# A change to a kernel

A Trainium2 kernel in raw Bass. Each change is traced through the code before it is run; then its result is given, and at the end why.

## The inputs

From the reference program:

~~~python
D_MODEL = 1024
BATCH = 1
SEQ = 1024
DEPTH = 1
DEC_BATCH = 8
DEC_SEQ = 4
PAST_LEN = 2048
PAGE_SIZE = 128
A_HEADS = 8
A_HD = 64
A_W = A_HEADS * A_HD
A_LORA_W = 64
A_LORA_A = 64
A_LORA_G = 128
LNX_EPS = 64e-5
L2_EPS = 1e-24
B_GROUPS = 4
B_GW = 128
B_W = B_GROUPS * B_GW
POOL_WINDOWS = (2, 4, 8, 16)
POOL_BUF = 15
C_HEADS = 8
C_HD = 64
C_W = C_HEADS * C_HD
C_KV = 2
C_HPG = C_HEADS // C_KV
C_KVW = C_KV * C_HD
CMP_BLOCK = 64
N_SEL = 16
WINDOW = 512
Q_BLOCK = 128
FORCE_SCORE = 1e4
NEG = -1e30
N_BUCKETS = 32
MAX_DIST = 128
N_MEM = 256
M_HEADS = 4
M_HD = 128
M_W = M_HEADS * M_HD
D_FF = 4 * D_MODEL
RMS_EPS = 1e-6
OFF_R = 0
OFF_WL = OFF_R + A_W
OFF_K = OFF_WL + A_LORA_W
OFF_V = OFF_K + A_W
OFF_AL = OFF_V + A_W
OFF_GL = OFF_AL + A_LORA_A
A_COLS = OFF_GL + A_LORA_G
OFF_POOL = A_COLS
OFF_Q = OFF_POOL + B_W
OFF_KV = OFF_Q + C_W
OFF_CG = OFF_KV + 6 * C_KVW
OFF_MG = OFF_CG + 3 * C_HEADS
N_IN = OFF_MG + 3 * D_MODEL
~~~

The reference program's inputs, by name, type and shape:

~~~text
x_prompt: float32 [1, 1024, 1024]
x_sample: float32 [8, 4, 1024]
state_rwkv: float32 [1, 8, 8, 64, 64]
state_shift: float32 [1, 8, 1792]
state_pool: float32 [1, 8, 15, 512]
cache_cmp_k: float32 [1, 160, 128, 2, 64]
cache_cmp_v: float32 [1, 160, 128, 2, 64]
cache_slc_k: float32 [1, 160, 128, 2, 64]
cache_slc_v: float32 [1, 160, 128, 2, 64]
cache_win_k: float32 [1, 8, 512, 2, 64]
cache_win_v: float32 [1, 8, 512, 2, 64]
cache_mem_k: float32 [1, 8, 256, 4, 128]
cache_mem_v: float32 [1, 8, 256, 4, 128]
page_table: int32 [8, 16]
mem_prompt: float32 [1, 256, 1024]
rel_bias: float32 [32, 8]
norm_mix_g: float32 [1, 1024]
w_in: float32 [1, 1024, 6680]
shift_mu: float32 [1, 1792]
rwkv_w0: float32 [1, 512]
rwkv_w2: float32 [1, 64, 512]
rwkv_a0: float32 [1, 512]
rwkv_a2: float32 [1, 64, 512]
rwkv_g2: float32 [1, 128, 512]
rwkv_kk: float32 [1, 512]
rwkv_ka: float32 [1, 512]
rwkv_rk: float32 [1, 8, 64]
rwkv_lnx_g: float32 [1, 512]
rwkv_lnx_b: float32 [1, 512]
pool_w: float32 [1, 4, 128, 128]
pool_scale: float32 [1, 512]
nsa_q_g: float32 [1, 64]
nsa_k_g: float32 [1, 3, 64]
w_br_a: float32 [1, 512, 1024]
w_br_b: float32 [1, 512, 1024]
w_br_c: float32 [1, 512, 1024]
w_out: float32 [1, 1024, 1024]
norm_memx_g: float32 [1, 1024]
norm_mem_g: float32 [1, 1024]
w_mq: float32 [1, 1024, 512]
w_mk: float32 [1, 1024, 512]
w_mv: float32 [1, 1024, 512]
mem_q_g: float32 [1, 128]
mem_k_g: float32 [1, 128]
w_mo: float32 [1, 512, 1024]
norm_ffn_g: float32 [1, 1024]
w_ff1: float32 [1, 1024, 4096]
w_ff2: float32 [1, 4096, 1024]
~~~

## The kernel

This version passes the check below. Parts that the changes do not touch are left out, as marked.

~~~python
from contextlib import ExitStack
import numpy as np
import concourse.bass as bass
from concourse import mybir
class Shared:
    pass
F32 = mybir.dt.float32
I32 = mybir.dt.int32
F32R = mybir.dt.float32r
ALU = mybir.AluOpType
ACT = mybir.ActivationFunctionType
AX = mybir.AxisListType
P = 128
D = 1024
KD = D // P
# ... lines 16 to 18 left out
T = TP + TS
NC3 = 3
NW = T // NC3
# ... lines 22 to 36 left out
RMS_EPS = 1e-6
# ... lines 38 to 137 left out
    mv, mkT = region("fm_values", 0, [P, 2, 512]), region("fm_keys_turned", 4, [P, 4, 256])
    mh, ml = region("fm_high", 16, [P, KD, 256], F32R), region("fm_low", 24, [P, KD, 256], F32R)
    raw = region("fm_raw", 32, [P, 2, 4, 256])
    mrstd, kg, ss = region("fm_rstd", 56, [P, 256]), region("fm_gain", 57, [P, P]), region("fm_key_sums", 57.5, [P, 8])
    wh, wl = region("fm_w_high", 40, [P, 2, 4, 256], F32R), region("fm_w_low", 48, [P, 2, 4, 256], F32R)
    ctx = ExitStack()
    with ctx:
        sb = lambda name, shape: ctx.enter_context(nc.sbuf_tensor(name, shape, F32))
        xin, prow = nc.alloc_sbuf_tensor_at("xin", [P, 3, D], F32, offset=ahead.at), sb("prow", [NPAR, P])
        srow = nc.alloc_sbuf_tensor_at("srow", [DB, A_COLS], F32, offset=K.slab_at)
        sq, rstd = sb("fx_squares", [P, 2, KD, NW]), sb("fx_rstd", [P, 2, NW])
        block = ctx.enter_context(nc.Block())
        s_sheet, s_srow = K.sem("const_in"), K.sem("shift_rows_in")
        s_prow, s_x = K.sem("param_rows_in"), K.sems("x_in", 3)
        s_par, s_sh, s_parc = K.sem("params_turned"), K.sem("shift_turned"), K.sem("params_copied")
        s_xt, s_xa, s_xv, s_kept = K.sem("x_turned"), K.sem("x_copied_act"), K.sem("x_copied_dve"), K.sem("x_kept")
        s_sq, s_sum, s_var, s_root, s_nrm, s_hi, s_lo = (K.sem("fx_" + x) for x in (
            "squared", "summed", "mean", "root", "normed", "high", "low"))
# ... lines 156 to 158 left out
        s_w, s_wh, s_wl, s_p, s_ev = K.sems("fm_w_in", 2), K.sem("fm_w_high_set"), K.sem("fm_w_low_set"), K.sem("fm_piece"), K.sem("fm_taken")
        s_kg, s_kss, s_krt, s_k, s_kt, s_ktc = (K.sem("fm_" + x) for x in (
            "gain_in", "key_mean", "key_root", "key_normed", "key_turned", "key_copied"))
        s_out, s_scr = K.out_sem("mk_stored"), K.sem("fm_scratch_stored")
        ntok = lambda i: P if i < NTI else TS
        chunk = lambda c: slice(NW * c, NW * c + NW)
# ... lines 165 to 206 left out
        def _(e):
            kept = K.x_dram.rearrange("p (k n) -> p k n", k=KD)
            for i in range(NTI + 1):
                e.wait_ge(s_xa, i + 1)
                e.wait_ge(s_xv, i + 1)
                e.dma_start(kept[:, :, P * i:P * i + ntok(i)], K.xT[:, :, P * i:P * i + ntok(i)]).then_inc(s_kept, 16)
            e.wait_ge(s_kept, 16 * (NTI + 1))
# ... lines 214 to 238 left out
            def squares(c):
                e.wait_ge(s_xv, tiles_of(c))
                if c >= 2:
                    e.wait_ge(s_lo, c - 1)
                e.drain()
                e.activation(sq[:, c % 2, :, :], K.xT[:, :, chunk(c)], ACT.Square).then_inc(s_sq, 1)
            def root(c):
                e.wait_ge(s_var, c + 1)
                e.activation(rstd[:, c % 2, :], rstd[:, c % 2, :], ACT.Sqrt).then_inc(s_root, 1)
# ... lines 248 to 250 left out
            def weight_high(p):
                e.wait_ge(s_w[p % 2], 16 * (p // 2 + 1))
                if p >= 2:
                    e.wait_ge(s_p, p - 1)
                e.activation(wh[:, p % 2, :, :], raw[:, p % 2, :, :], ACT.Copy).then_inc(s_wh, 1)
            def take(u):
                e.wait_ge(s_p, 2 * u + 2)
                dst, b = (mk, mk, mv, mv)[u], pbank(u, 0)
                e.activation(dst[:, :, 256 * (u % 2):256 * (u % 2) + 256], K.ps[:, b:b + 2, 0:256], ACT.Copy).then_inc(s_ev, 1)
# ... lines 260 to 305 left out
            def sums(c):
                e.wait_ge(s_sq, c + 1)
                if c >= 2:
                    e.wait_ge(s_var, c - 1)
                for k in range(KD):
                    mm = e.matmul(K.ps[:, 4 + c % 2, 0:NW], K.c("ones"), sq[:, c % 2, k, :], start=k == 0, stop=k == KD - 1)
                mm.then_inc(s_sum, 1)
# ... lines 313 to 392 left out
            def weight_low(p):
                e.wait_ge(s_wh, p + 1)
                e.tensor_tensor(wl[:, p % 2, :, :], raw[:, p % 2, :, :], wh[:, p % 2, :, :].bitcast(F32), ALU.subtract).then_inc(s_wl, 1)
# ... lines 396 to 456 left out
def side_moves(block, K, name, moves):
    s_moved = K.sem(name + "_moved")
    @block.gpsimd
    def _(e):
        for dst, src in moves:
            e.dma_start(dst, src).then_inc(s_moved, 16)
        e.wait_ge(s_moved, 16 * len(moves))
def stage_rms(nc, K, name, src, hi, lo, gain, ntok, moves=()):
    nchunk = -(-ntok // NW)
    w = ntok // nchunk
    ctx = ExitStack()
    with ctx:
        sq = ctx.enter_context(nc.sbuf_tensor(name + "_sq", [P, 2, KD, w], F32))
        rstd = ctx.enter_context(nc.sbuf_tensor(name + "_rstd", [P, 2, w], F32))
        block = ctx.enter_context(nc.Block())
        s_sq, s_sum, s_nrm, s_hi = (K.sem(name + x) for x in ("_squared", "_summed", "_normed", "_high"))
        s_var, s_root, s_lo = K.sem(name + "_mean"), K.sem(name + "_root"), K.sem(name + "_low")
# ... lines 474 to 477 left out
            def squares(c):
                if c >= 2:
                    e.wait_ge(s_lo, c - 1)
                e.activation(sq[:, c % 2, :, :], src[:, :, w * c:w * c + w], ACT.Square).then_inc(s_sq, 1)
# ... lines 482 to 490 left out
        def _(e):
            for c in range(nchunk):
                e.wait_ge(s_sq, c + 1)
                if c >= 2:
                    e.wait_ge(s_var, c - 1)
                for k in range(KD):
                    mm = e.matmul(K.ps[:, c % 2, 0:w], K.c("ones"), sq[:, c % 2, k, :], start=k == 0, stop=k == KD - 1)
                mm.then_inc(s_sum, 1)
# ... lines 499 to 518 left out
        def _(e):
            for m in range(nblk):
                e.activation(hi[:, m, :], src[:, m, :], ACT.Copy).then_inc(s_hi, 1)
        @block.vector
        def _(e):
            for m in range(nblk):
                e.wait_ge(s_hi, m + 1)
                e.tensor_tensor(lo[:, m, :], src[:, m, :], hi[:, m, :].bitcast(F32), ALU.subtract)
NRAW = 3
NSPL = 2
# ... lines 529 to 531 left out
    R.raw = ctx.enter_context(nc.sbuf_tensor(tag + "_raw", [P, nraw, kb, P], F32))
    R.s_in = K.sems(tag + "_weights_in", nraw)
    return R
def weight_slots(nc, K, ctx, tag, kb, nraw=NRAW, ahead=None):
    W = Shared()
    R = ahead or raw_slots(nc, K, ctx, tag, kb, nraw)
    W.kb, W.nraw, W.raw, W.s_in = kb, R.nraw, R.raw, R.s_in
    W.pre = W.nraw if ahead else 0
    W.hi = ctx.enter_context(nc.sbuf_tensor(tag + "_high", [P, NSPL, kb, P], F32R))
    W.lo = ctx.enter_context(nc.sbuf_tensor(tag + "_low", [P, NSPL, kb, P], F32R))
    W.s_hi, W.s_lo, W.s_mm = K.sem(tag + "_weights_high"), K.sem(tag + "_weights_low"), K.sem(tag + "_product")
    return W
def load_block(e, W, m, pieces):
    if m >= W.nraw:
        e.wait_ge(W.s_lo, m - W.nraw + 1)
    at = 0
    for src in pieces:
        w = src.shape[1]
        e.dma_start(W.raw[:, m % W.nraw, :, at:at + w], src.rearrange("(k p) n -> p k n", p=P)).then_inc(W.s_in[m % W.nraw], 16)
        at += w
def high_block(e, W, m, landed, per=1):
    e.wait_ge(W.s_in[m % W.nraw], 16 * landed)
    if m >= NSPL:
        e.wait_ge(W.s_mm, per * (m - NSPL + 1))
    e.activation(W.hi[:, m % NSPL, :, :], W.raw[:, m % W.nraw, 0:W.kb, :], ACT.Copy).then_inc(W.s_hi, 1)
def low_block(e, W, m):
    e.wait_ge(W.s_hi, m + 1)
    e.tensor_tensor(W.lo[:, m % NSPL, :, :], W.raw[:, m % W.nraw, 0:W.kb, :], W.hi[:, m % NSPL, :, :].bitcast(F32),
                    ALU.subtract).then_inc(W.s_lo, 1)
# ... lines 561 to 570 left out
    ctx = ExitStack()
# ... lines 572 to 574 left out
        W = weight_slots(nc, K, ctx, tag, KD, ahead=ahead)
# ... lines 576 to 578 left out
        block = ctx.enter_context(nc.Block())
# ... lines 580 to 586 left out
        def _(e):
            for m in range(W.pre, count):
                load_block(e, W, m, [K.d["w_in"][0, :, c0:c0 + w] for c0, w in BLOCKS[first + m]])
            if shifted:
                e.dma_start(K.keep[:, :], K.d["keep"].partition_broadcast(P)).then_inc(s_keep, 16)
                e.wait_ge(s_keep, 16)
        @block.tensor
        def _(e):
            for m in range(count):
                e.wait_ge(W.s_lo, m + 1)
                if m >= 2:
                    e.wait_ge(s_raw, m - 1)
                product(e, K, W, m, xh, xl, 3 * (m % 2), range(KD)).then_inc(W.s_mm, 1)
# ... lines 600 to 649 left out
def stage_rwkv_prep(nc, K, xs, ld):
    KK, A, L = K.oA, K.oB, K.oC
    ctx = ExitStack()
    with ctx:
        w2 = ctx.enter_context(nc.sbuf_tensor("rw_w2a2", [P, 512], F32))
        sq = ctx.enter_context(nc.sbuf_tensor("rw_sq", [P, 2, T], F32))
        rt = ctx.enter_context(nc.sbuf_tensor("rw_root", [32 * NC3, NW], F32))
# ... lines 657 to 661 left out
        block = ctx.enter_context(nc.Block())
# ... lines 663 to 666 left out
        s_kk, s_sq, s_ss = K.sem("rw_kk_scaled"), K.sem("rw_kk_squared"), K.sem("rw_kk_summed")
# ... lines 668 to 758 left out
    ctx = ExitStack()
# ... lines 760 to 763 left out
        sb = lambda nm, sh: ctx.enter_context(nc.sbuf_tensor("sc" + tag + nm, sh, F32))
        D1, D2 = sb("D1", [P, 4, n]), sb("D2", [P, 4, n])
        EN = sb("EN", [P, 4, n])
        NB = min(2, nchunk)
# ... lines 768 to 785 left out
        block = ctx.enter_context(nc.Block())
        sem = lambda nm: K.sem(f"sc{tag}_{nm}")
# ... lines 788 to 791 left out
        s_mn, s_t1, s_t1c, s_z, s_x = sem("level_masked"), sem("level_half"), sem("level_half_copied"), sem("level_step"), sem("inverse_updated")
# ... lines 793 to 796 left out
        ps = K.ps
        bank = lambda h: 2 * (h % 2) + h // 4
# ... lines 799 to 1101 left out
    ctx = ExitStack()
    with ctx:
        sb = lambda nm, sh: ctx.enter_context(nc.sbuf_tensor("rs_" + nm, sh, F32))
# ... lines 1105 to 1113 left out
        block = ctx.enter_context(nc.Block())
        sem = lambda nm: K.sem("rs_" + nm)
# ... lines 1116 to 1122 left out
        ps = K.ps
        states = (S0, S1)
        heads = [(64 * (h % 2), h // 2) for h in range(8)]
# ... lines 1126 to 1420 left out
def stage_rwkv_states(nc, K, tag, S0, src, outs):
    nb = DB if tag == "S" else 1
    ctx = ExitStack()
    nm = f"st{tag}{'i' if src is not None else 'o'}"
    with ctx:
        rows = ctx.enter_context(nc.sbuf_tensor(nm + "rows", [64, nb, 8, 64], F32))
        low = ctx.enter_context(nc.sbuf_tensor(nm + "low", [64, nb, 8, 64], F32)) if outs is not None else None
        block = ctx.enter_context(nc.Block())
        s_in, s_t, s_c = K.sem(nm + "_in"), K.sem(nm + "_turned"), K.sem(nm + "_copied")
        s_low, s_out = K.sem(nm + "_lowered"), K.out_sem(nm + "_stored")
# ... lines 1431 to 1433 left out
            def _(e):
                e.dma_start(rows[:, :, :, :], src.rearrange("b h i j -> i b h j")).then_inc(s_in, 16)
# ... lines 1436 to 1445 left out
            def _(e):
                for b in range(nb):
                    e.wait_ge(s_t, b + 1)
                    for z in range(2):
                        e.tensor_copy(st4[64 * z:64 * z + 64, :, b, :],
                                      K.ps[0:64, b % 2, :].rearrange("p (c z d) -> p c z d", z=2, d=64)[:, :, z, :])
                    e.drain().then_inc(s_c, 1)
# ... lines 1453 to 1472 left out
            def _(e):
                e.wait_ge(s_c, nb)
                e.dma_start(outs.rearrange("b h i j -> i b h j"), rows[:, :, :, :]).then_inc(s_out, 16)
                e.wait_ge(s_out, 16)
def stage_rwkv_out(nc, K, xs, xs_at, moves, kv_raw):
    Y = K.oA
    ctx = ExitStack()
    with ctx:
        free_at = xs_at + 4 * B_WA * T
        g2 = nc.alloc_sbuf_tensor_at("ro_g2", [P, 512], F32, offset=free_at)
        spread = nc.alloc_sbuf_tensor_at("ro_to_channels", [32 * NC3, 4 * P], F32, offset=free_at + 2048)
        sq = ctx.enter_context(nc.sbuf_tensor("ro_sq", [P, 2, T], F32))
        rkk = ctx.enter_context(nc.sbuf_tensor("ro_rk", [P, 2, T], F32))
        rt = ctx.enter_context(nc.sbuf_tensor("ro_root", [32 * NC3, NW], F32))
        block = ctx.enter_context(nc.Block())
        s_w, s_sg, s_mean, s_cen, s_sq, s_rk, s_var, s_ve, s_rt, s_inv, s_bon, s_bonu, s_sp, s_spu, s_g = (K.sem("ro_" + x) for x in (
# ... lines 1489 to 1491 left out
        c3 = lambda ap: ap.rearrange("p (c n) -> p c n", c=NC3)
        bank = lambda z: K.ps[:, 3 * z:3 * z + 3, 0:NW]
        @block.sync
        def _(e):
            e.dma_start(g2[:, :], K.d["rwkv_g2"][0]).then_inc(s_w, 16)
            load_spread(e, K, spread, "H", s_w)
            for q in range(2):
                load_kv_piece(e, K, kv_raw, q, K.out_sem(f"kv_w_in{q}"))
# ... lines 1500 to 1510 left out
        def _(e):
            hs = K.c("headsum")
            def over(z, lhs, rhs):
# ... lines 1514 to 1542 left out
        def _(e):
            for c in range(4):
                e.wait_ge(s_mean, c + 1)
                e.scalar_tensor_tensor(c3(Y[:, c, :]), bank(c % 2), -1.0 / 64, c3(Y[:, c, :]), ALU.mult, ALU.add).then_inc(s_cen, 1)
# ... lines 1547 to 1552 left out
            e.wait_ge(s_var, 4)
            e.tensor_scalar(rt[:, :], K.ps[0:32 * NC3, 6, 0:NW], LNX_EPS, None, ALU.add).then_inc(s_ve, 1)
            for c in range(4):
                e.wait_ge(s_bon, c + 1)
                e.tensor_tensor(c3(xs[:, B_V + c, :]), c3(xs[:, B_V + c, :]), bank(1), ALU.mult).then_inc(s_bonu, 1)
                if c + 2 < 4:
                    bonus_terms(c + 2)
                if c == 0:
                    e.wait_ge(s_rt, 1)
                    e.reciprocal(rt[:, :], rt[:, :]).then_inc(s_inv, 1)
            for c in range(4):
                e.wait_ge(s_sp, c + 1)
                e.tensor_tensor(c3(Y[:, c, :]), c3(Y[:, c, :]), bank(0), ALU.mult).then_inc(s_spu, 1)
# ... lines 1566 to 1571 left out
                e.tensor_tensor(c3(Y[:, c, :]), c3(Y[:, c, :]), bank(1), ALU.mult).then_inc(s_spu, 1)
def stage_move(nc, K, name, moves):
    with nc.Block() as block:
        s_moved = K.sem(name)
        @block.gpsimd
        def _(e):
            for dst, src in moves:
                e.dma_start(dst, src).then_inc(s_moved, 16)
            e.wait_ge(s_moved, 16 * len(moves))
def head_map(K, heads):
    at = CCOL["tochan" + heads][0]
    return K.d["sheet"][0:8, at:at + 4 * P]
def load_spread(e, K, spread, heads, sem):
    for n in range(NC3):
        e.dma_start(spread[32 * n:32 * n + 8, :], head_map(K, heads)).then_inc(sem, 16)
def head_means(e, K, heads, c, sq, bank):
    for n in range(NC3):
        pick = K.c("blk")[:, 30 - 2 * c:62 - 2 * c] if heads == "H" else K.c("whole")[:, 3 - c:35 - c]
        mm = e.matmul(K.ps[32 * n:32 * n + 32, bank, 0:NW], pick, sq[:, NW * n:NW * n + NW],
                      start=c == 0, stop=c == 3)
    return mm
def head_spread(e, K, spread, c, rt, bank):
    for n in range(NC3):
# ... lines 1595 to 1601 stand in the diff
        rt = ctx.enter_context(nc.sbuf_tensor(name + "_root", [32 * NC3, NW], F32))
# ... lines 1603 to 1608 stand in the diff
        s_sq, s_sum, s_me, s_rt, s_inv, s_sp, s_used = (K.sem(f"{name}_{x}") for x in (
            "squared", "summed", "mean", "rooted", "inverted", "spread", "spread_used"))
        c3 = lambda ap: ap.rearrange("p (c n) -> p c n", c=NC3)
        @block.scalar
        def _(e):
            for c in range(4):
                if c >= 2:
                    e.wait_ge(s_sum, c - 1)
                e.activation(sq[:, c % 2, :], q[:, c, :], ACT.Square).then_inc(s_sq, 1)
            e.wait_ge(s_me, 1)
            e.activation(rt[:, :], rt[:, :], ACT.Sqrt).then_inc(s_rt, 1)
        @block.tensor
        def _(e):
            for c in range(4):
                e.wait_ge(s_sq, c + 1)
                head_means(e, K, heads, c, sq[:, c % 2, :], 6).then_inc(s_sum, 1)
# ... lines 1625 to 1631 left out
        def _(e):
            e.wait_ge(s_sum, 4)
# ... lines 1634 to 1636 left out
            e.reciprocal(rt[:, :], rt[:, :]).then_inc(s_inv, 1)
# ... lines 1638 to 1641 left out
def load_kv_piece(e, K, raw, q, sem):
# ... lines 1643 to 1646 left out
def stage_kv(nc, K, kvt, xh, xl, near, cb, b31, idx, raw, wh1, wl1, ahead, order):
    HW = KVG // 2
    ctx = ExitStack()
    with ctx:
# ... lines 1651 to 1653 left out
        block = ctx.enter_context(nc.Block())
        s_pg, s_bt = K.sem("kv_pages_in"), K.sem("kv_bias_tiles_in")
        s_in = [K.out_sem("kv_w_in0"), K.out_sem("kv_w_in1")]
        s_hi, s_lo, s_mm, s_cp = K.sem("kv_high"), K.sem("kv_low"), K.sem("kv_product"), K.sem("kv_copied")
# ... lines 1658 to 1699 left out
        def _(e):
            def high(q):
# ... lines 1702 to 1714 left out
        def _(e):
            for q in range(8):
                e.wait_ge(s_hi, q + 1)
                k = 2 * (q % 4)
                e.tensor_tensor(wl[q // 4][:, k:k + 2, :], raw[:, q % 2, :, :], wh[q // 4][:, k:k + 2, :].bitcast(F32), ALU.subtract).then_inc(s_lo, 1)
            e.wait_ge(s_pg, 16 * DB)
            e.tensor_scalar(idx[:, :], pages[:, :], 8.0, K.c("eighth"), ALU.mult, ALU.add)
def stage_projections(nc, K, qT, EP, ES, kvt, xh, xl, ahead):
    ctx = ExitStack()
    with ctx:
        sb = lambda nm, sh: ctx.enter_context(nc.sbuf_tensor("pp_" + nm, sh, F32))
        W = weight_slots(nc, K, ctx, "pp", KD, ahead=ahead)
# ... lines 1727 to 1729 left out
        run, runs = sb("sums", [P, 2, 15 + TP]), sb("sums_s", [P, 2, DB, 15 + DT])
        ksq = nc.alloc_sbuf_tensor_at("pp_kv_sq", [P, 2, 8, 2, 64], F32, offset=tmp_at)
        block = ctx.enter_context(nc.Block())
        sem = lambda nm: K.sem("pp_" + nm)
        s_in, s_g, s_t, s_tc = sem("pool_in"), sem("kv_gain_in"), sem("state_turned"), sem("state_copied")
        s_v, s_r, s_k = sem("kv_mean"), sem("kv_rooted"), sem("kv_normed")
        s_raw, s_ext, s_d, s_z, s_w = sem("taken"), sem("extended"), sem("differences"), sem("mapped"), sem("scaled")
        s_out, s_rows = K.out_sem("kv_stored"), K.out_sem("kv_rows_stored")
        names = ("cmp_k", "cmp_v", "slc_k", "slc_v", "win_k", "win_v")
        K.kv_stores = 6 + 4 + 2
# ... lines 1740 to 1744 left out
        def _(e):
# ... lines 1746 to 1752 left out
            for z, nm in enumerate(names):
                lo = NTI - 4 if z >= 4 else 0
# ... lines 1755 to 1758 left out
        def _(e):
            e.wait_ge(s_k, 1)
            for z in (4, 5):
                for b in range(DB):
                    e.dma_start(K.d["s_" + names[z]][0, b, 512 - DT:512].rearrange("t g d -> t (g d)"),
                                kvt[DT * b:DT * b + DT, NTI, P * z:P * z + P]).then_inc(s_rows, 16)
        @block.tensor
        def _(e):
            ident = K.c("ident")
            def block_product(m):
                e.wait_ge(W.s_lo, m + 1)
                if m >= 2:
                    e.wait_ge(s_raw, m - 1)
                product(e, K, W, m, xh, xl, 3 * (m % 2), range(KD)).then_inc(W.s_mm, 1)
# ... lines 1773 to 1801 left out
        def _(e):
            def take(m):
# ... lines 1804 to 1814 left out
            def scaled(g):
# ... lines 1816 to 1902 left out
def stage_nsa_keys(nc, K, qT, kvt, kcd, vc, kh, kl, ksn, kwn, near, nearT, cb, b31, va, vbd, EP, ES, tail):
    scale = 0.125
    ctx = ExitStack()
    with ctx:
        sb = lambda nm, sh: ctx.enter_context(nc.sbuf_tensor("nk_" + nm, sh, F32))
        kc, sq, rt = sb("kc", [P, 16]), sb("sq", [P, 16]), sb("rt", [P, 16])
        qsq, qrt, spread = sb("q_sq", [P, 2, T]), sb("q_root", [32 * NC3, NW]), sb("q_to_channels", [32 * NC3, 4 * P])
        block = ctx.enter_context(nc.Block())
        s_t, s_c, s_new, s_m, s_sq, s_s, s_v, s_r = (K.sem("nk_" + x) for x in (
            "turned", "copied", "new_turned", "means", "squared", "summed", "mean_sq", "rooted"))
# ... lines 1913 to 1919 left out
        K.tail_stores = 2 * len(pieces) + 1
        c3 = lambda ap: ap.rearrange("p (c n) -> p c n", c=NC3)
        qbank = lambda c: 4 if c % 2 == 0 else 0
        @block.sync
        def _(e):
            load_spread(e, K, spread, "H", s_map)
            e.wait_ge(s_tc, 1)
            for b, at, c0, w in pieces:
                e.dma_start(K.d["p_state_shift"][0, :, c0:c0 + w], tail[14:15, b, at:at + w]).then_inc(s_tout, 16)
            for b, at, c0, w in pieces:
                e.dma_start(K.d["s_state_shift"][0, :, c0:c0 + w], tail[15 + DT - 1:TAIL:DT, b, at:at + w]).then_inc(s_tout, 16)
# ... lines 1931 to 2113 left out
    ctx = ExitStack()
    with ctx:
        sb = lambda nm, sh, d=F32: ctx.enter_context(nc.sbuf_tensor("np_" + nm, sh, d))
# ... lines 2117 to 2125 left out
        block = ctx.enter_context(nc.Block())
# ... lines 2127 to 2428 left out
        def _(e):
            e.wait_ge(K.out_sem("kv_stored"), 16 * K.kv_stores)
            e.wait_ge(K.out_sem("tail_stored"), 16 * K.tail_stores)
            e.wait_ge(K.out_sem("kv_rows_stored"), 16 * 2 * DB)
            e.wait_ge(K.out_sem("pool_rows_stored"), 16 * (1 + DB))
SS, SWN, SCM = PAST + DT, 512 + DT, 32
SROW = SS + SWN + SCM
def stage_sample_rows(nc, K, kvt, qT, Qbd, bias, grow, vnew):
    with nc.sbuf_tensor("sr_gates", [TS, 24], F32) as gates, nc.Block() as block:
# ... lines 2438 to 2440 left out
        def _(e):
            v = K.bvec.tensor
            for t in range(DT):
                r = slice(t, P, DT)
                e.dma_start(bias[r, 0:SS], bass.AP(tensor=v, offset=REV - PAST - t, ap=[[0, 4], [BVL, 8], [1, SS]])).then_inc(s_b, 16)
                e.dma_start(bias[r, SS:SS + SWN], bass.AP(tensor=v, offset=REV - 512 - t, ap=[[0, 4], [BVL, 8], [1, SWN]])).then_inc(s_b, 16)
# ... lines 2447 to 2476 left out
    ctx = ExitStack()
    with ctx:
        sb = lambda nm, sh: ctx.enter_context(nc.sbuf_tensor("ss_" + nm, sh, F32))
        ck, cv, sk = (sb(x, [P, 2, SLOTS * P]) for x in ("ck", "cv", "sk"))
        kc, sq, rt = sb("kc", [P, SCM]), sb("sq", [P, SCM]), sb("rt", [P, SCM])
        block = ctx.enter_context(nc.Block())
        s_c, s_k, s_wk = (K.sems("ss_" + x, 2) for x in ("means_in", "keys_in", "window_in"))
        s_t, s_tc = K.sem("ss_turned"), K.sem("ss_turned_copied")
        s_m, s_mc, s_sq, s_sm, s_v, s_r, s_kc = (K.sem("ss_" + x) for x in (
            "means", "means_copied", "squared", "summed", "mean_sq", "rooted", "block_keys"))
# ... lines 2487 to 2501 left out
        def _(e):
            for b in range(DB):
                if b >= 2:
                    e.wait_ge(s_t, NTG * (b - 1))
                e.dma_start(wk[:, b % 2, :, :], K.d["cache_win_k"][0, b].rearrange("(i p) g d -> p i (g d)", p=P)).then_inc(s_wk[b % 2], 16)
# ... lines 2507 to 2614 left out
def stage_sample_softmax(nc, K, S, coef, grow, moves):
    ctx = ExitStack()
    with ctx:
        sb = lambda nm, sh: ctx.enter_context(nc.sbuf_tensor("sx_" + nm, sh, F32))
# ... lines 2619 to 2621 left out
        block = ctx.enter_context(nc.Block())
        s_mx, s_ex, s_pc, s_sc = K.sem("sx_max"), K.sem("sx_exps"), K.sem("sx_block_probs"), K.sem("sx_block_scores")
        RNG = ((0, SS), (SS, SS + SWN), (SS + SWN, SROW))
        OUT = -3e30
        @block.sync
        def _(e):
            for dst, src in moves:
                e.dma_start(dst.bitcast(F32), src.bitcast(F32)).then_inc(K.out_sem("xn_again"), 16)
        @block.vector
        def _(e):
            for q in range(2):
                e.tensor_tensor(S[:, q, SS:SS + 4], S[:, q, SS:SS + 4], K.c("edgeS"), ALU.add)
                e.drain()
                for z in (2, 1):
                    lo, hi = RNG[z]
# ... lines 2637 to 2667 left out
        def _(e):
            for q in range(2):
                for n, z in enumerate((2, 1, 0)):
                    lo, hi = RNG[z]
                    e.wait_ge(s_mx, 3 * q + n + 1)
                    e.activation(S[:, q, lo:hi], S[:, q, lo:hi], ACT.Exp, bias=nm[:, q, z:z + 1], accum_out=sm[:, q, z:z + 1])
                    e.drain().then_inc(s_ex, 1)
        @block.tensor
        def _(e):
            for q in range(2):
                e.wait_ge(s_pc, q + 1)
                e.matmul(K.ps[:, q, 0:SCM], K.c("heads4"), pc[:, :], start=True, stop=True).then_inc(s_sc, 1)
def stage_sample_values(nc, K, S, coef, vcb, vnew, idx, spare):
    ctx = ExitStack()
    NB4 = 20
    with ctx:
        sb = lambda nm, sh: ctx.enter_context(nc.sbuf_tensor("sv_" + nm, sh, F32))
        sv = sb("v", [P, 3, SLOTS * P])
        low = lambda nm, sh, at: nc.alloc_sbuf_tensor_at("sv_" + nm, sh, F32, offset=spare + 4 * at)
# ... lines 2687 to 2689 left out
        block = ctx.enter_context(nc.Block())
# ... lines 2691 to 2694 left out
        def _(e):
            for b in range(DB):
                if b >= 3:
                    e.wait_ge(s_used, b - 2)
                gather(e, sv[:, b % 3, :], K.d["cache_slc_v"], idx, b).then_inc(s_pgs[b % 3], 16)
        @block.sync
        def _(e):
            for b in range(DB):
                if b >= 2:
                    e.wait_ge(s_used, b - 1)
                e.dma_start(wv[:, b % 2, :, :], K.d["cache_win_v"][0, b].rearrange("(i p) g d -> p i (g d)", p=P)).then_inc(s_wv[b % 2], 16)
# ... lines 2706 to 2774 left out
def stage_merge(nc, K, h, xh, xl, spare):
    names = ("w_br_a", "w_br_b", "w_br_c")
    srcs = (K.oA, K.oB, K.oC)
    ctx = ExitStack()
    with ctx:
        W = weight_slots(nc, K, ctx, "me", KD, 2)
        wb = ctx.enter_context(nc.sbuf_tensor("me_branch_w", [P, 2, 4, P], F32))
        sg, tmp = spare[:, 0:2, :], spare[:, 2, :]
        block = ctx.enter_context(nc.Block())
# ... lines 2784 to 2823 left out
        def _(e):
            c3 = lambda ap: ap.rearrange("p (c n) -> p c n", c=NC3)
            low_block(e, W, 0)
            low_block(e, W, 1)
            for u in range(NU):
# ... lines 2829 to 2834 left out
                e.tensor_tensor(c3(dst), c3(sg[:, u % 2, :]), K.ps[:, 3:6, 0:NW], ALU.mult).then_inc(s_h, 1)
# ... lines 2836 to 2839 left out
def stage_product(nc, K, tag, w, kb, nblk, rh, rl, dst, add):
    ctx = ExitStack()
    with ctx:
        W = weight_slots(nc, K, ctx, tag, kb)
        block = ctx.enter_context(nc.Block())
        s_out = K.sem(tag + "_taken")
        c3 = lambda ap: ap.rearrange("p (c n) -> p c n", c=NC3)
        bank = lambda m: K.ps[:, 3 * (m % 2):3 * (m % 2) + 3, 0:NW]
        @block.sync
        def _(e):
            for m in range(nblk):
                load_block(e, W, m, [w(m)])
        @block.tensor
        def _(e):
            for m in range(nblk):
                e.wait_ge(W.s_lo, m + 1)
                if m >= 2:
                    e.wait_ge(s_out, m - 1)
                product(e, K, W, m, rh, rl, 3 * (m % 2), range(kb)).then_inc(W.s_mm, 1)
        @block.scalar
        def _(e):
            for m in range(nblk):
                high_block(e, W, m, m // NRAW + 1)
        @block.vector
        def _(e):
            low_block(e, W, 0)
            low_block(e, W, 1)
            for m in range(nblk):
                e.wait_ge(W.s_mm, m + 1)
                if add:
                    e.tensor_tensor(c3(dst[:, m, :]), c3(dst[:, m, :]), bank(m), ALU.add).then_inc(s_out, 1)
                else:
# ... lines 2872 to 2930 stand in the diff
    RING = GB + 1
    units = [("up", j) for j in range(GB)]
    for g in range(NG):
        up = [("up", GB * (g + 1) + j) for j in range(GB)] if g + 1 < NG else []
        units += up[:1] + [("down", g, q) for q in range(KD // 2)] + up[1:]
    NU = len(units)
    done = []
    for un in units:
        done.append((done[-1] if done else 0) + (1 if un[0] == "up" else 2))
    kinds = [un[0] for un in units for _ in range(1 if un[0] == "up" else 2)]
    ctx = ExitStack()
    with ctx:
        W = weight_slots(nc, K, ctx, "ff", KD)
        hh = ctx.enter_context(nc.sbuf_tensor("ff_hidden_high", [P, RING, T], F32R))
        hl = ctx.enter_context(nc.sbuf_tensor("ff_hidden_low", [P, RING, T], F32R))
        act = ctx.enter_context(nc.sbuf_tensor("ff_act", [P, 2, T], F32))
        block = ctx.enter_context(nc.Block())
        s_hh, s_hl, s_read_up, s_read_down = (K.sem("ff_" + x) for x in (
            "hidden_high", "hidden_low", "up_read", "down_read"))
        c3 = lambda ap: ap.rearrange("p (c n) -> p c n", c=NC3)
        bank = lambda n: K.ps[:, 3 * (n % 2):3 * (n % 2) + 3, 0:NW]
        @block.sync
        def _(e):
            for u, un in enumerate(units):
# ... lines 2955 to 2957 left out
                if u >= NRAW:
                    e.wait_ge(W.s_lo, u - NRAW + 1)
                src = K.d["w_ff2"][0][GB * P * un[1]:GB * P * (un[1] + 1), 2 * P * un[2]:2 * P * un[2] + 2 * P]
                e.dma_start(W.raw[:, u % NRAW, :, :].rearrange("p (k z) n -> p k (z n)", z=2),
                            src.rearrange("(k p) n -> p k n", p=P)).then_inc(W.s_in[u % NRAW], 16)
        @block.tensor
        def _(e):
            def bank_free(n):
                if n >= 2:
                    e.wait_ge(s_read_up if kinds[n - 2] == "up" else s_read_down, kinds[:n - 1].count(kinds[n - 2]))
            n = 0
            for u, un in enumerate(units):
                e.wait_ge(W.s_lo, u + 1)
                if un[0] == "up":
                    bank_free(n)
                    mm = product(e, K, W, u, xh, xl, 3 * (n % 2), range(KD))
                    mm.then_inc(W.s_mm, 1)
# ... lines 2975 to 2977 left out
                e.wait_ge(s_hl, GB * (g + 1))
# ... lines 2979 to 3028 left out
def stage_mem_prompt(nc, K, q, mkT, mv, o):
# ... lines 3030 to 3101 left out
def stage_mem_sample(nc, K, q, o):
# ... lines 3103 to 3201 left out
def stage_store(nc, K, x):
    ctx = ExitStack()
    with ctx:
# ... lines 3205 to 3207 left out
        s_out = [K.out_sem(f"so_stored{z}") for z in range(3)]
# ... lines 3209 to 3219 left out
        def _(e):
            for i in range(NTI + 1):
                n = P if i < NTI else TS
                e.wait_ge(s_t, i + 1)
                if i >= 3:
                    e.wait_ge(s_out[i % 3], 16 * (i // 3))
                e.activation(rows[0:n, i % 3, 0:512], K.ps[0:n, 2 * (i % 2), :], ACT.Copy).then_inc(s_a, 1)
        @block.vector
        def _(e):
            for i in range(NTI + 1):
                n = P if i < NTI else TS
                e.wait_ge(s_t, i + 1)
                if i >= 3:
                    e.wait_ge(s_out[i % 3], 16 * (i // 3))
                e.tensor_copy(rows[0:n, i % 3, 512:1024], K.ps[0:n, 2 * (i % 2) + 1, :]).then_inc(s_v, 1)
# ... lines 3235 to 3248 left out
        def _(e):
            e.memset(tile[:, :, :], 0.0)
def build(nc, aps):
    with ExitStack() as ctx:
# ... lines 3253 to 3257 left out
        def sem(name):
            K.live.append(nc.alloc_semaphore(name))
            return K.live[-1]
# ... lines 3261 to 3279 left out
        def on_slab(name, at, blocks, dtype=F32):
            return nc.alloc_sbuf_tensor_at(name, [P, blocks, T], dtype, offset=slab + at * T * 4)
        K.slab_at = slab
        K.oA, K.oB, K.oC = (on_slab(n, 4 * z, 4) for z, n in enumerate(("oA", "oB", "oC")))
        K.x_dram = nc.dram_tensor("x_channel_major", (P, KD * T), F32).ap()
        K.xh_dram = nc.dram_tensor("xn_high", (P, KD * T), F32R).ap()
        K.xl_dram = nc.dram_tensor("xn_low", (P, KD * T), F32R).ap()
        K.mkT_dram = nc.dram_tensor("mem_keys_turned", (P, 4 * 256), F32).ap()
        K.mv_dram = nc.dram_tensor("mem_values", (P, 2 * 512), F32).ap()
# ... lines 3289 to 3302 left out
        with nc.sbuf_tensor("xs", [P, NSHIFT, T], F32) as xs:
            xh, xl = on_slab("xn_h", 0, KD, F32R), on_slab("xn_l", KD, KD, F32R)
            ld = on_slab("ld", 12, 4)
            with ExitStack() as c0:
                ahead = raw_slots(nc, K, c0, "pj", KD, NRAW)
                with nc.sbuf_tensor("xT", [P, KD, T], F32) as K.xT:
# ... lines 3309 to 3313 left out
            with nc.sbuf_tensor("stP", [P, 4, 64], F32) as stP:
# ... lines 3315 to 3317 left out
            with nc.sbuf_tensor("stS", [P, 4, DB, 64], F32) as stS:
# ... lines 3319 to 3323 left out
        with ExitStack() as c1:
            s1 = lambda name, shape: c1.enter_context(nc.sbuf_tensor(name, shape, F32))
# ... lines 3326 to 3329 left out
            near, cb = s1("near", [P, 8, 2 * P]), s1("cb", [P, 8, 30])
            idx = c1.enter_context(nc.sbuf_tensor("s_page_rows", [P, DB], mybir.dt.uint32))
            with ExitStack() as c2:
                sc = lambda name, shape: c2.enter_context(nc.sbuf_tensor(name, shape, F32))
                order = [B_POOL + g for g in range(4)] + [B_Q + c for c in range(4)]
                with ExitStack() as c3:
                    ahead = raw_slots(nc, K, c3, "pp", KD, 2)
                    stage_kv(nc, K, kvt, xh2, xl2, near, cb, b31, idx, kv_raw, kv_high1, kv_low1, ahead, order)
# ... lines 3338 to 3340 left out
                kh, kl = (c2.enter_context(nc.sbuf_tensor(n, [P, 2, 2, TP], F32R)) for n in ("keys_high", "keys_low"))
                nearT, va, vbd = sc("near_turned", [P, 2, 8, P]), sc("values_ones", [P, 2, NTI, 2, 65]), sc("vc_by_head", [P, 512])
                stage_nsa_keys(nc, K, qT, kvt, kcd, vc, kh, kl, ksn, kwn, near, nearT, cb, b31, va, vbd, EP, ES, tail)
                stage_nsa_prompt(nc, K, qT, kvt, kcd, va, vbd, kh, kl, near, nearT, cb)
            reuse_semaphores()
            with ExitStack() as c2:
                sc = lambda name, shape: c2.enter_context(nc.sbuf_tensor(name, shape, F32))
                Ssc = sc("s_scores", [P, 2, SROW])
                coef, grow = sc("s_coef", [P, 2, 3]), sc("s_gates", [P, 2, 3])
                vnew, vcb = sc("s_vnew", [DT, DB, 2, P]), sc("s_vcb", [SCM, DB, P])
                Qbd = nc.alloc_sbuf_tensor_at("s_qbd", [P, DB, 32], F32, offset=near_at)
                wk = nc.alloc_sbuf_tensor_at("s_window_keys", [P, 2, 4, P], F32, offset=near_at + DB * 32 * 4)
                with nc.sbuf_tensor("s_bias", [P, SROW], F32) as bias:
                    stage_sample_rows(nc, K, kvt, qT, Qbd, bias, grow, vnew)
                    KT = nc.alloc_sbuf_tensor_at("s_keys_turned", [P, SS + SWN], F32, offset=slab + 12 * T * 4)
                    stage_sample_scores(nc, K, Qbd, bias, Ssc, vcb, ksn, kwn, idx, KT, wk)
                stage_sample_softmax(nc, K, Ssc, coef, grow, ((flat(xh3), K.xh_dram), (flat(xl3), K.xl_dram)))
                stage_sample_values(nc, K, Ssc, coef, vcb, vnew, idx, slab + 12 * T * 4)
# ... lines 3359 to 3377 stand in the diff
        reuse_semaphores()
        xh, xl = on_slab("xf_h", 0, KD, F32R), on_slab("xf_l", KD, KD, F32R)
        stage_rms(nc, K, "ffn", x, xh, xl, "norm_ffn_g", T)
        stage_ffn(nc, K, xh, xl, x)
        stage_store(nc, K, x)
_INS = ["x_prompt", "x_sample", "state_rwkv", "state_shift", "state_pool", "cache_cmp_k", "cache_cmp_v", "cache_slc_k",
        "cache_slc_v", "cache_win_k", "cache_win_v", "cache_mem_k", "cache_mem_v", "page_table", "mem_prompt", "rel_bias",
        "norm_mix_g", "w_in", "shift_mu", "rwkv_w0", "rwkv_w2", "rwkv_a0", "rwkv_a2", "rwkv_g2", "rwkv_kk", "rwkv_ka",
        "rwkv_rk", "rwkv_lnx_g", "rwkv_lnx_b", "pool_w", "pool_scale", "nsa_q_g", "nsa_k_g", "w_br_a", "w_br_b", "w_br_c",
        "w_out", "norm_memx_g", "norm_mem_g", "w_mq", "w_mk", "w_mv", "mem_q_g", "mem_k_g", "w_mo", "norm_ffn_g",
        "w_ff1", "w_ff2"]
_OUTS = [("y_prompt", (1, TP, D)), ("y_sample", (DB, DT, D)),
# ... lines 3390 to 3416 left out
~~~

## The check

Each version is built for the chip and then run in the instruction-level simulator with its race detector on. The run must end, and the outputs must be finite and agree with the reference within bounds. A version can fail by a data race, a semaphore race, a deadlock, NaN or inf, wrong values, a read of memory that it has not written, or a refusal by the build. The simulator fills memory that was never written with NaN and refuses most reads of bytes that still belong to an earlier tile.

## Change 1, to the kernel above

~~~diff
--- before.py
+++ after.py
@@ -1595,7 +1595,7 @@
         mm = e.matmul(K.ps[:, bank + n, 0:NW], spread[32 * n:32 * n + 8, P * c:P * c + P], rt[32 * n:32 * n + 8, :],
                       start=True, stop=True)
     return mm
-def stage_head_rms(nc, K, name, q, heads, width, gain, scale):
+def stage_head_rms(nc, K, name, q, heads, width, gain, scale, moves):
     ctx = ExitStack()
     with ctx:
         sq = ctx.enter_context(nc.sbuf_tensor(name + "_sq", [P, 2, T], F32))
@@ -1603,6 +1603,7 @@
         spread = ctx.enter_context(nc.sbuf_tensor(name + "_to_channels", [32 * NC3, 4 * P], F32))
         block = ctx.enter_context(nc.Block())
         s_map = K.sem(name + "_map_in")
+        side_moves(block, K, name, moves)
         @block.sync
         def _(e):
             load_spread(e, K, spread, heads, s_map)
@@ -2872,59 +2873,190 @@
                     e.tensor_copy(c3(dst[:, m, :]), bank(m)).then_inc(s_out, 1)
                 if m + 2 < nblk:
                     low_block(e, W, m + 2)
-def stage_merged_out(nc, K, w, h, hh, hl, x):
-    ctx = ExitStack()
-    with ctx:
-        W = weight_slots(nc, K, ctx, "wo", KD)
-        block = ctx.enter_context(nc.Block())
-        s_hh, s_hl, s_out = K.sem("wo_merged_high"), K.sem("wo_merged_low"), K.sem("wo_taken")
-        s_x = K.sems("wo_x_in", KD)
-        c3 = lambda ap: ap.rearrange("p (c n) -> p c n", c=NC3)
-        bank = lambda m: K.ps[:, 3 * (m % 2):3 * (m % 2) + 3, 0:NW]
+def stage_merged_query(nc, K, w, wq, h, hh, hl, x, q, h_at, free_at):
+    slot_bytes = 2 * KD * P * 4
+    raw = nc.alloc_sbuf_tensor_at("mw_raw", [P, NRAW, KD, P], F32, offset=free_at)
+    near = nc.alloc_sbuf_tensor_at("mw_slots", [P, 6, 2, KD, P], F32R, offset=free_at + NRAW * KD * P * 4)
+    over = nc.alloc_sbuf_tensor_at("mw_slots_over_h", [P, 2, 2, KD, P], F32R, offset=h_at)
+    sq = nc.alloc_sbuf_tensor_at("mw_squares", [P, KD, NW], F32, offset=h_at + 2 * slot_bytes + 512)
+    rstd = nc.alloc_sbuf_tensor_at("mw_rstd", [P, 2, NW], F32, offset=h_at + 2 * slot_bytes + 512 + KD * NW * 4)
+    NB = KD + 4
+    with nc.Block() as block:
+        s_hh, s_hl, s_x = K.sem("mw_merged_high"), K.sem("mw_merged_low"), K.sems("mw_x_in", NC3)
+        s_in, s_wh, s_wl = K.sems("mw_weights_in", NRAW), K.sem("mw_weights_high"), K.sem("mw_weights_low")
+        s_mm, s_out = K.sem("mw_product"), K.sem("mw_taken")
+        s_sq, s_sum, s_var, s_root, s_nrm, s_xh, s_xl = (K.sem("mw_" + n) for n in (
+            "squared", "summed", "mean", "root", "normed", "high", "low"))
+        chunk = lambda c: slice(NW * c, NW * c + NW)
+        slot = lambda j: near[:, j % KD, :, :, :] if j % KD < 6 else over[:, j % KD - 6, :, :, :]
+        bank = lambda n: K.ps[:, n % 4, 0:NW]
+        count = lambda c, m: KD * c + m + 1
+        qcount = lambda c, m: KD * NC3 + 4 * c + m + 1
         @block.sync
         def _(e):
+            for j in range(NB):
+                if j >= NRAW:
+                    e.wait_ge(s_wl, j - NRAW + 1)
+                src = w(j) if j < KD else wq(j - KD)
+                e.dma_start(raw[:, j % NRAW, :, :], src.rearrange("(k p) n -> p k n", p=P)).then_inc(s_in[j % NRAW], 16)
+        @block.gpsimd
+        def _(e):
+            kept = K.x_dram.rearrange("p (k n) -> p k n", k=KD)
+            for c in range(NC3):
+                if c:
+                    e.wait_ge(s_wl, 3 * c)
+                e.dma_start(x[:, :, chunk(c)], kept[:, :, chunk(c)]).then_inc(s_x[c], 16)
+        @block.tensor
+        def _(e):
+            def block_product(j, c, n):
+                o = bank(n)
+                if n >= 4:
+                    e.wait_ge(s_out, n - 3)
+                for k in range(KD):
+                    e.matmul(o, slot(j)[:, 0, k, :], hh[:, k, chunk(c)], start=k == 0, stop=False)
+                    e.matmul(o, slot(j)[:, 0, k, :], hl[:, k, chunk(c)], start=False, stop=False)
+                    mm = e.matmul(o, slot(j)[:, 1, k, :], hh[:, k, chunk(c)], start=False, stop=k == KD - 1)
+                mm.then_inc(s_mm, 1)
+            def sums(c):
+                e.wait_ge(s_sq, c + 1)
+                for k in range(KD):
+                    mm = e.matmul(K.ps[:, 4 + c % 2, 0:NW], K.c("ones"), sq[:, k, :], start=k == 0, stop=k == KD - 1)
+                mm.then_inc(s_sum, 1)
+            for c in range(NC3):
+                e.wait_ge(s_hl, c + 1)
+                for m in range(KD):
+                    if c == 0:
+                        e.wait_ge(s_wl, m + 1)
+                    block_product(m, c, KD * c + m)
+                    if c and m == 1:
+                        sums(c - 1)
+            for c in range(NC3):
+                e.wait_ge(s_xl, c + 1)
+                for m in range(4):
+                    if c == 0:
+                        e.wait_ge(s_wl, KD + m + 1)
+                    block_product(KD + m, c, KD * NC3 + 4 * c + m)
+                    if c == 0 and m == 1:
+                        sums(2)
+        @block.scalar
+        def _(e):
+            def merged_high(c):
+                e.activation(hh[:, :, chunk(c)], h[:, :, chunk(c)], ACT.Copy).then_inc(s_hh, 1)
+            def weight_high(j):
+                e.wait_ge(s_in[j % NRAW], 16 * (j // NRAW + 1))
+                if j in (6, 7):
+                    e.wait_ge(s_hl, NC3)
+                if j >= KD:
+                    e.wait_ge(s_mm, count(2, j - KD))
+                e.activation(slot(j)[:, 0, :, :], raw[:, j % NRAW, :, :], ACT.Copy).then_inc(s_wh, 1)
+            def squares(c):
+                e.wait_ge(s_out, count(c, KD - 1))
+                e.wait_ge(s_hl, NC3)
+                if c:
+                    e.wait_ge(s_xl, c)
+                e.activation(sq[:, :, :], x[:, :, chunk(c)], ACT.Square).then_inc(s_sq, 1)
+            def root(c):
+                e.wait_ge(s_var, c + 1)
+                e.activation(rstd[:, c % 2, :], rstd[:, c % 2, :], ACT.Sqrt).then_inc(s_root, 1)
+            def norm_high(c):
+                e.wait_ge(s_nrm, c + 1)
+                e.wait_ge(s_mm, count(c, KD - 1))
+                e.activation(hh[:, :, chunk(c)], sq[:, :, :], ACT.Copy).then_inc(s_xh, 1)
+            merged_high(0)
+            weight_high(0)
+            weight_high(1)
+            merged_high(1)
+            weight_high(2)
+            merged_high(2)
+            for j in range(3, KD):
+                weight_high(j)
+            squares(0)
+            root(0)
+            norm_high(0)
+            squares(1)
+            root(1)
+            weight_high(KD)
+            norm_high(1)
+            for j in range(KD + 1, NB):
+                weight_high(j)
+            squares(2)
+            root(2)
+            norm_high(2)
+        @block.vector
+        def _(e):
+            def merged_low(c):
+                e.wait_ge(s_hh, c + 1)
+                e.tensor_tensor(hl[:, :, chunk(c)], h[:, :, chunk(c)], hh[:, :, chunk(c)].bitcast(F32), ALU.subtract).then_inc(s_hl, 1)
+            def weight_low(j):
+                e.wait_ge(s_wh, j + 1)
+                e.tensor_tensor(slot(j)[:, 1, :, :], raw[:, j % NRAW, :, :], slot(j)[:, 0, :, :].bitcast(F32), ALU.subtract).then_inc(s_wl, 1)
+            def add(c, m):
+                e.wait_ge(s_mm, count(c, m))
+                if m == 0:
+                    e.wait_ge(s_x[c], 16)
+                e.tensor_tensor(x[:, m, chunk(c)], x[:, m, chunk(c)], bank(KD * c + m), ALU.add).then_inc(s_out, 1)
+            def take(c, m):
+                e.wait_ge(s_mm, qcount(c, m))
+                e.tensor_copy(q[:, m, chunk(c)], bank(KD * NC3 + 4 * c + m)).then_inc(s_out, 1)
+            def variance(c):
+                e.wait_ge(s_sum, c + 1)
+                e.tensor_scalar(rstd[:, c % 2, :], K.ps[:, 4 + c % 2, 0:NW], 1.0 / D, RMS_EPS, ALU.mult, ALU.add).then_inc(s_var, 1)
+            def inverse(c):
+                e.wait_ge(s_root, c + 1)
+                e.reciprocal(rstd[:, c % 2, :], rstd[:, c % 2, :])
+                e.drain()
+            def scaled(c, k0):
+                for k in range(k0, k0 + 4):
+                    e.scalar_tensor_tensor(sq[:, k, :], x[:, k, chunk(c)], K.p("norm_memx_g", k), rstd[:, c % 2, :], ALU.mult, ALU.mult)
+                if k0:
+                    e.drain().then_inc(s_nrm, 1)
+            def norm_low(c):
+                e.wait_ge(s_xh, c + 1)
+                e.tensor_tensor(hl[:, :, chunk(c)], sq[:, :, :], hh[:, :, chunk(c)].bitcast(F32), ALU.subtract).then_inc(s_xl, 1)
+            merged_low(0)
+            weight_low(0)
+            weight_low(1)
+            merged_low(1)
+            weight_low(2)
+            merged_low(2)
             for m in range(KD):
-                load_block(e, W, m, [w(m)])
-        @block.gpsimd
-        def _(e):
-            for m in range(KD):
-                e.dma_start(x[:, m, :], K.x_dram[:, T * m:T * m + T]).then_inc(s_x[m], 16)
-        @block.tensor
-        def _(e):
-            for m in range(KD):
-                e.wait_ge(W.s_lo, m + 1)
-                if m >= 2:
-                    e.wait_ge(s_out, m - 1)
-                for c in range(NC3):
-                    o, n = K.ps[:, 3 * (m % 2) + c, 0:NW], slice(NW * c, NW * c + NW)
-                    for k in range(KD):
-                        if m == 0 and c == 0:
-                            e.wait_ge(s_hl, k + 1)
-                        e.matmul(o, W.hi[:, m % NSPL, k, :], hh[:, k, n], start=k == 0, stop=False)
-                        e.matmul(o, W.hi[:, m % NSPL, k, :], hl[:, k, n], start=False, stop=False)
-                        mm = e.matmul(o, W.lo[:, m % NSPL, k, :], hh[:, k, n], start=False, stop=k == KD - 1)
-                mm.then_inc(W.s_mm, 1)
-        @block.scalar
-        def _(e):
-            for k in range(KD):
-                e.activation(hh[:, k, :], h[:, k, :], ACT.Copy).then_inc(s_hh, 1)
-                if k in (3, 5):
-                    high_block(e, W, k // 2 - 1, 1)
-            for m in range(2, KD):
-                high_block(e, W, m, m // NRAW + 1)
-        @block.vector
-        def _(e):
-            for k in range(KD):
-                e.wait_ge(s_hh, k + 1)
-                e.tensor_tensor(hl[:, k, :], h[:, k, :], hh[:, k, :].bitcast(F32), ALU.subtract).then_inc(s_hl, 1)
-                if k in (3, 5):
-                    low_block(e, W, k // 2 - 1)
-            for m in range(KD):
-                e.wait_ge(W.s_mm, m + 1)
-                e.wait_ge(s_x[m], 16)
-                e.tensor_tensor(c3(x[:, m, :]), c3(x[:, m, :]), bank(m), ALU.add).then_inc(s_out, 1)
-                if m + 2 < KD:
-                    low_block(e, W, m + 2)
+                if m + 3 < KD:
+                    weight_low(m + 3)
+                add(0, m)
+            for c in (1, 2):
+                add(c, 0)
+                add(c, 1)
+                add(c, 2)
+                variance(c - 1)
+                add(c, 3)
+                inverse(c - 1)
+                scaled(c - 1, 0)
+                add(c, 4)
+                scaled(c - 1, 4)
+                if c == 2:
+                    weight_low(KD)
+                add(c, 5)
+                norm_low(c - 1)
+                add(c, 6)
+                if c == 2:
+                    weight_low(KD + 1)
+                add(c, 7)
+            weight_low(KD + 2)
+            weight_low(KD + 3)
+            take(0, 0)
+            take(0, 1)
+            variance(2)
+            take(0, 2)
+            inverse(2)
+            scaled(2, 0)
+            take(0, 3)
+            scaled(2, 4)
+            take(1, 0)
+            norm_low(2)
+            for m in range(1, 4):
+                take(1, m)
+            for m in range(4):
+                take(2, m)
 def stage_ffn(nc, K, xh, xl, x):
     GB = 4
     NG = 4 * D // P // GB
@@ -3359,19 +3491,19 @@
         reuse_semaphores()
         block_of = lambda w: lambda m: w[:, P * m:P * m + P]
         x = sb("x", [P, KD, T])
+        h_at = nc.sbuf_base
         with nc.sbuf_tensor("h", [P, KD, T], F32) as h:
             stage_merge(nc, K, h, xh3, xl3, on_slab("merge_spare", 12, 4))
             hh, hl = on_slab("h_h", 0, KD, F32R), on_slab("h_l", KD, KD, F32R)
-            stage_merged_out(nc, K, block_of(K.d["w_out"][0]), h, hh, hl, x)
-        mkT, mv = sb("mkT", [P, 4, 256]), sb("mv", [P, 2, 512])
-        xh = on_slab("xm_h", 0, KD, F32R)
-        with nc.sbuf_tensor("xm_l", [P, KD, T], F32R) as xl:
-            stage_rms(nc, K, "memx", x, xh, xl, "norm_memx_g", T,
-                      ((mkT[:, :, :].rearrange("p h n -> p (h n)"), K.mkT_dram), (mv[:, :, :].rearrange("p i n -> p (i n)"), K.mv_dram)))
-            stage_product(nc, K, "mq", block_of(K.d["w_mq"][0]), KD, 4, xh, xl, K.oC, False)
-        stage_head_rms(nc, K, "memq", K.oC, "M", P, "mem_q_g", 1.0)
-        stage_mem_prompt(nc, K, K.oC, mkT, mv, K.oA)
-        stage_mem_sample(nc, K, K.oC, K.oA)
+            q = nc.alloc_sbuf_tensor_at("mem_queries", [P, 4, T], F32, offset=h_at)
+            stage_merged_query(nc, K, block_of(K.d["w_out"][0]), block_of(K.d["w_mq"][0]), h, hh, hl, x, q, h_at, nc.sbuf_base)
+        with ExitStack() as c1:
+            sq = lambda name, shape: c1.enter_context(nc.sbuf_tensor(name, shape, F32))
+            q, mkT, mv = sq("q_mem", [P, 4, T]), sq("mkT", [P, 4, 256]), sq("mv", [P, 2, 512])
+            stage_head_rms(nc, K, "memq", q, "M", P, "mem_q_g", 1.0,
+                           ((mkT[:, :, :].rearrange("p h n -> p (h n)"), K.mkT_dram), (mv[:, :, :].rearrange("p i n -> p (i n)"), K.mv_dram)))
+            stage_mem_prompt(nc, K, q, mkT, mv, K.oA)
+            stage_mem_sample(nc, K, q, K.oA)
         oh, ol = on_slab("om_h", 4, 4, F32R), on_slab("om_l", 8, 4, F32R)
         stage_split(nc, K, "om", K.oA, oh, ol, 4)
         stage_product(nc, K, "mo", block_of(K.d["w_mo"][0]), 4, KD, oh, ol, x, True)
~~~

### Trace

1. The hunks, in order.
- `stage_head_rms` gains `moves` and calls `side_moves`, which issues GpSimd DMAs into `mkT` and `mv` with a full wait on `memq_moved`.
- `stage_merged_out` becomes `stage_merged_query`. Placed tensors: `raw` and `near` above `h`; `over`, `sq` and `rstd` on the bytes of `h`. It uses PSUM banks 0-3 and 4-5 and seventeen `mw_` semaphores or sets.
- `build`: `h_at`, `mem_queries` at `h_at`, and the removal of `stage_rms` "memx" and `stage_product` "mq". A new tensor `q_mem` is passed to the three memory stages.

2. Byte layout from `h_at`. TP = 1024 and TS = 32 give T = 1056 and NW = 352.
- `h` takes 8·1056·4 = 33792 bytes; `slot_bytes` = 8192.
- `over`: 0 to 16384.
- `sq`: 16896 to 16896 + 11264 = 28160.
- `rstd`: 28160 to 30976, inside `h`.
- `q`: 4·1056·4 = 16896 bytes, so 0 to 16896. It overlaps `over` and ends where `sq` begins.
- `raw` plus `near` take 12288 + 49152 = 61440 bytes. The old W took 12288 + 8192 + 8192 = 28672. The lines that size the rest are left out, so the total cannot be formed.

3. Do `over`, `sq` and `rstd` overwrite `h` too early? The readers of `h` are `merged_high(c)` and `merged_low(c)`.
- `weight_high(6)` and `weight_high(7)` wait `s_hl >= 3`, which means all three `merged_low` are complete. Each of those waited on `s_hh`.
- `weight_low(6)` follows through `s_wh >= 7`.
- `squares(c)` waits `s_hl >= 3` itself.
- `variance(0)` writes `rstd` after `s_sum >= 1`, which follows `squares(0)`.
All three tensors start after the last read of `h`.

4. Does `take` overwrite slots 6 and 7 while TensorE reads them? The last readers are products 22 and 23 (c = 2, m = 6, 7). `take(0, 0)` waits `s_mm >= qcount(0,0) = 25`. The Trainium skill, "PSUM — Partial Sum Buffer", states that matmuls start and complete in program order, so both products are done. Query weights j = 8..11 map to slots 0..3 in `near`, clear of `q`.

5. Weight ring.
- The load of j waits `s_wl >= j-2`, so `weight_low(j-3)` is done, and it waited for `weight_high(j-3)`. For j = 3 the value is 1; for j = 11 it is 9.
- `s_in[j%3]` is waited at 16, 32, 48 and 64. The next DMA on the same semaphore cannot issue until `weight_low(j)` is done, so one DMA per semaphore is in flight.
- `weight_high(8)` waits `s_mm >= count(2,0) = 17`, the last reader of slot 0. For j = 11 the value is 20, the reader of slot 3.
- `s_wh` and `s_wl` each rise in j order from a single engine.

6. PSUM banks. Product n waits `s_out >= n-3`, the evacuation of product n-4 in the same bank. VectorE increments `s_out` in the order add 0..23, take(0,0..3), take(1,0..3), take(2,0..3), which is n order.
- `sums(0)` uses bank 4 and `sums(1)` bank 5.
- `sums(2)` reuses bank 4 with no `s_var` wait. It waits `s_sq >= 3`; `squares(2)` waits `s_xl >= 2`; `norm_low(1)` lies far behind `variance(0)` through `root(0)` and `norm_high(0)`. That chain orders the write after the read.
Each group owns its bank, with `start=k == 0` on its first matmul only.

7. Reuse of `sq`, `rstd`, `hh` and `hl`.
- `scaled(c)` overwrites `sq` after `s_root`, which follows `s_var` and `s_sum`, so the sums have read it.
- `squares(c+1)` waits `s_xl >= c+1`, and `norm_low(c)` waited for `norm_high(c)`.
- `norm_high(c)` waits `s_mm >= 8, 16, 24`, the last merged product on that chunk. `norm_low(c)` inherits this through `s_xh`.
- `scaled` reads `x` after `s_out >= 8c+8`, by the same chain, and reads `rstd` after `e.drain()`.
- `variance(2)` rewrites `rstd[:, 0]` long after the drain in `scaled(0, 4)`.
- `s_nrm` rides on a drain, which is a completion signal.

8. Deadlock search.
- Chunk 0: `weight_low(6)` precedes `add(0,3)` and needs `weight_high(6)`, which needs `s_hl >= 3` and a load gated on `s_wl >= 4`. Both come earlier. Product 4 needs `add(0,0)`, which has already been issued.
- The `x` loads wait `s_wl >= 3, 6`, both reached during chunk 0.
- Chunk 1: `sums(0)` follows product 9 and needs `squares(0)`, which needs `s_out >= 8`, already met. `add(1,2)` then gets product 10.
- Chunk 2: `sums(1)` needs `squares(1)`, which needs `s_out >= 16` and `s_xl >= 1`; both are met in chunk 1. ScalarE runs `root(1)`, `weight_high(8)` (17), `norm_high(1)`, `weight_high(9)` (18). VectorE runs `weight_low(8)`, `norm_low(1)`, `weight_low(9)` in the matching order. The load of j = 11 needs only `weight_low(8)`.
- Query phase: `weight_low(10)` and `weight_low(11)` come first, products 24 and 25 run, and `sums(2)` needs `s_out >= 24` and `s_xl >= 2`. `take(0,2)` follows `variance(2)`. Product 32 needs `s_xl >= 3`; `norm_low(2)` comes after `take(1,0)`, which needs only product 28 (`s_xl >= 2`, `s_out >= 25`).
No cycle forms.

9. Removed waits and legality. The removed stage loaded `mkT` and `mv`; `side_moves` now does so and waits 32 before its block ends. The GpSimd DMAs are F32 to F32 with runs of 352 elements. Each VectorE instruction has at most one PSUM input, and each matmul output of 352 columns fits a bank.

10. Who writes `q_mem` before its first read? `take` writes `q[:, m, chunk(c)]`, and that `q` is the tensor `mem_queries`. After `h` is released, `build` rebinds the name: `q, mkT, mv = sq("q_mem", [P, 4, T]), ...`. This is a fresh `nc.sbuf_tensor`. The first access in `stage_head_rms` is `e.activation(sq[:, c % 2, :], q[:, c, :], ACT.Square)` for c = 0, with no wait and no earlier write; `moves` covers only `mkT` and `mv`.
- If the allocator returns `h_at`, the bytes hold the queries but were written under `mem_queries`. The simulator refuses most reads of bytes that still belong to an earlier tile.
- If it returns another address, the bytes are stale or unwritten.
No printed line writes `q_mem` first. How the builder treats a placed tensor aliased by a later allocation, the Trainium skill does not say. The printed aliases in this change (`over`, `sq`, `rstd`) are each written under their own name before use; `q_mem` is not.

11. Weighing. The synchronisation in `stage_merged_query` closes on every count traced, with no race or cycle found. The space total is open, and a refusal there would come first, but no printed line shows an overflow. The read of `q_mem` occurs on every schedule. The forecast is that the run stops at the first `Square` of "memq" on bytes owned by `mem_queries`.

Verdict before the run: it reads memory that it has not written, or goes out of bounds (chance of passing: 27 in 100).

### Result

The version read memory that it had not written, or went out of bounds.

~~~text
RuntimeError: Attempt to read data for sbuf tensor q_mem (id: 206) accessed memory that's potentially conflicting with
  - mem_queries_17909 (line 3498, 
~~~

## Trying a fix

Step 10 found it: `q_mem` (id 206) is the reader, while line 3498 in the cut message belongs to `mem_queries_17909`. The repair must pass the written handle `q` on; the fresh tensor may only reserve its bytes. Copying, or holding both, would need more space.

~~~diff
--- before.py
+++ after.py
@@ -3500,5 +3500,5 @@
         with ExitStack() as c1:
             sq = lambda name, shape: c1.enter_context(nc.sbuf_tensor(name, shape, F32))
-            q, mkT, mv = sq("q_mem", [P, 4, T]), sq("mkT", [P, 4, 256]), sq("mv", [P, 2, 512])
+            held, mkT, mv = sq("q_mem", [P, 4, T]), sq("mkT", [P, 4, 256]), sq("mv", [P, 2, 512])
             stage_head_rms(nc, K, "memq", q, "M", P, "mem_q_g", 1.0,
                            ((mkT[:, :, :].rearrange("p h n -> p (h n)"), K.mkT_dram), (mv[:, :, :].rearrange("p i n -> p (i n)"), K.mv_dram)))
~~~

The three memory stages now read the tensor that `take` wrote. `q_mem` still reserves 16896 bytes from the base `h` used, so `mkT` and `mv` stay clear, and the space total is unchanged. Reads of `h` after `over` was placed suggest that an allocation alone claims no bytes. The remaining risk is a fault in the memory stages or wrong values that the refused read hid; the counts traced favour a pass. Chance of passing: 86 in 100.

The patched version passed the check.

The run confirms that reading through `mem_queries` passes the check and that no second fault was hidden; the patched version was not run on a chip. The patch only quiets the check: if `q_mem` starts at `h_at`, as the order of the printed allocations implies, no instruction or address changes, and the patch gives up neither overlap nor space. The sentence "Copying, or holding both, would need more space" above is false for copying: a copy onto the same bytes needs no more. No other printed line needs mending.

## Why change 1 failed

The rule comes from the check: the simulator refuses most reads of bytes that still belong to an earlier tile. Before the change `stage_product` wrote the queries to `K.oC`, and the memory stages read `K.oC`, one tensor throughout. After it, `take` wrote them as `mem_queries`, and `build` passed `q_mem`, a later allocation over those bytes that nothing had written under its own name.

Likely only the checker objects. `q_mem` has the shape of `mem_queries` and is the first allocation after `h`, which began at `h_at`. A chip would then read the right bytes (not run).

The trace in hindsight. Step 10 decided it: "No printed line writes `q_mem` first". Step 1 holds one false count: the diff creates fifteen `mw_` semaphores or sets, not seventeen; no later step rests on it. Step 9's runs of 352 elements are those of the `x` loads; the two `moves` carry 1024 elements per partition. The message settles step 10's two branches in favour of an overlap with `mem_queries`, and it shows how the simulator treats a read through a later allocation over a placed tensor. The space total left open in steps 2 and 11 rested on left-out lines; the version reached the simulator, so it fits. The trace named no second fault, and the patched version keeps `stage_merged_query` unchanged.

To carry over. When one stage writes a tensor placed with `alloc_sbuf_tensor_at` and a later allocation is meant to cover the same bytes, check that the reading stage receives the handle that was written. A fresh tensor over those bytes may reserve the space, but the simulator refuses most reads through it before it is written under its own name.
